# A change to a kernel

A Trainium2 kernel in raw Bass. Each change is traced through the code before it is run; then its result is given, and at the end why.

## The inputs

From the reference program:

~~~python
D_MODEL = 1024
BATCH = 1
SEQ = 256
DEPTH = 2
N_A = DEPTH // 2
N_B = DEPTH - N_A
N_DENSE = (DEPTH + 1) // 2
N_MOE = DEPTH // 2
LA_HEADS = 8
LA_DK = 128
LA_DV = 128
QK_W = LA_HEADS * LA_DK
V_W = LA_HEADS * LA_DV
QKV_W = 2 * QK_W + V_W
A_PROJ_W = QKV_W + V_W + 2 * LA_HEADS
CONV_W = 4
CHUNK = 64
SW_HEADS = 16
SW_KV_HEADS = 4
SW_GROUP = SW_HEADS // SW_KV_HEADS
SW_HD = 64
Q_W = SW_HEADS * SW_HD
KV_W = SW_KV_HEADS * SW_HD
WINDOW = 128
BLOCK = 128
N_BUCKETS = 32
MAX_DIST = 128
D_FF = 3584
N_EXPERTS = 8
TOP_K = 2
EPS = 1e-6
NEG_INF = -1e30
kernel_name = "yoco_gdn_swa_sink_moe"
_drawn_inputs = setup_inputs
def setup_inputs(seed: int = 0) -> dict:
    key = jax.random.key(seed)
    ks = iter(jax.random.split(key, 32))
    D = D_MODEL
    def nrm(shape, scale):
        return jax.random.normal(next(ks), shape, jnp.float32) * scale
    def gain(shape):
        return 1.0 + nrm(shape, 0.02)
    x = nrm((BATCH, SEQ, D), 1.0)
    a_norm = gain((N_A, D))
    a_w_in = nrm((N_A, D, A_PROJ_W), D ** -0.5)
    a_conv = nrm((N_A, CONV_W, QKV_W), CONV_W ** -0.5)
    a_log_decay = jnp.log(jax.random.uniform(next(ks), (N_A, LA_HEADS), jnp.float32, 1.0, 16.0))
    dt = jnp.exp(jax.random.uniform(next(ks), (N_A, LA_HEADS), jnp.float32,
                                    math.log(1e-3), math.log(1e-1)))
    a_dt_bias = dt + jnp.log(-jnp.expm1(-dt))
    a_out_norm = gain((N_A, LA_DV))
    a_w_out = nrm((N_A, V_W, D), V_W ** -0.5)
    kv_norm = gain((D,))
    kv_w = nrm((D, 2 * KV_W), D ** -0.5)
    k_norm = gain((SW_HD,))
    b_norm = gain((N_B, D))
    b_w_q = nrm((N_B, D, Q_W), D ** -0.5)
    q_norm = gain((N_B, SW_HD))
    b_sinks = nrm((N_B, SW_HEADS), 1.0)
    b_w_o = nrm((N_B, Q_W, D), Q_W ** -0.5)
    rel_bias = nrm((N_BUCKETS, SW_HEADS), 0.5)
    ffn_norm = gain((DEPTH, D))
    dense_w_gate = nrm((N_DENSE, D, D_FF), D ** -0.5)
    dense_w_up = nrm((N_DENSE, D, D_FF), D ** -0.5)
    dense_w_down = nrm((N_DENSE, D_FF, D), D_FF ** -0.5)
    moe_router = nrm((N_MOE, D, N_EXPERTS), D ** -0.5)
    moe_w_gate = nrm((N_MOE, N_EXPERTS, D, D_FF), D ** -0.5)
    moe_w_up = nrm((N_MOE, N_EXPERTS, D, D_FF), D ** -0.5)
    moe_w_down = nrm((N_MOE, N_EXPERTS, D_FF, D), D_FF ** -0.5)
    return {"x": x, "a_norm": a_norm, "a_w_in": a_w_in, "a_conv": a_conv,
            "a_log_decay": a_log_decay, "a_dt_bias": a_dt_bias, "a_out_norm": a_out_norm,
            "a_w_out": a_w_out, "kv_norm": kv_norm, "kv_w": kv_w, "k_norm": k_norm,
            "b_norm": b_norm, "b_w_q": b_w_q, "q_norm": q_norm, "b_sinks": b_sinks,
            "b_w_o": b_w_o, "rel_bias": rel_bias, "ffn_norm": ffn_norm,
            "dense_w_gate": dense_w_gate, "dense_w_up": dense_w_up, "dense_w_down": dense_w_down,
            "moe_router": moe_router, "moe_w_gate": moe_w_gate, "moe_w_up": moe_w_up,
            "moe_w_down": moe_w_down}
def setup_inputs(seed=0):
    import zlib
    import numpy as np
    out = dict(_drawn_inputs(seed))
    spreads = {}
    factors = {'k_norm': 4.7, 'b_norm': 5.383, 'q_norm': 8.0, 'b_sinks': 22.081}
    for name, (base, spread) in spreads.items():
        noise = np.random.default_rng([zlib.crc32(name.encode()), seed]).standard_normal(out[name].shape)
        drawn = base * np.exp(spread * noise) if base else spread * noise
        out[name] = __import__('jax').numpy.asarray(drawn.astype(out[name].dtype))
    for name, factor in factors.items():
        out[name] = (out[name] * factor).astype(out[name].dtype)
    return out
~~~

## The kernel

This version passes the check below. Parts that the changes do not touch are left out, as marked.

~~~python
from contextlib import ExitStack
import concourse.bass as bass
from concourse import mybir
import numpy as np
F32 = mybir.dt.float32
F32R = mybir.dt.float32r
I32 = mybir.dt.int32
U32 = mybir.dt.uint32
ALU = mybir.AluOpType
ACT = mybir.ActivationFunctionType
AX = mybir.AxisListType.X
P = 128
D = 1024
KT = D // P
S = 256
TT = S // P
# ... lines 17 to 19 left out
SW_HEADS, SW_KV, HD = 16, 4, 64
FF = 3584
FS = 512
# ... lines 23 to 31 left out
POW_Q = [9, 10, 12, 13]
# ... lines 33 to 43 left out
U_KV = U_FF + 3 * NSL
U_Q, U_O = U_KV + 1, U_KV + 3
U_MOE = U_KV + 5
def slot_of(n):
    return n % FRONT if n < U_FF else RING[(n - U_FF) % SLOTS]
# ... lines 49 to 114 left out
def build(nc, x, a_norm, a_w_in, a_conv, a_log_decay, a_dt_bias, a_out_norm, a_w_out, kv_norm, kv_w,
# ... lines 116 to 119 left out
    NLEV = (c_levels.shape[1] - D) // P
    c_zero = c_levels[:, NLEV * P:NLEV * P + D]
    with ExitStack() as ctx:
# ... lines 123 to 127 left out
        ring = sb("ring", [P, SLOTS, KT, FS])
        h = sb("h", [P, TT, D])
        BS = TT * D
        hs = sb("hs", [P, BS])
        hnT = sb("hnT", [P, BS])
        cbuf = sb("cbuf", [P, 3, BS])
        zbuf = sb("zbuf", [P, BS])
        xbuf = sb("xbuf", [P, 4, BS])
# ... lines 136 to 150 left out
        bk = [ctx.enter_context(nc.psum_tensor(f"bank{i}", [P, 512], F32)) for i in range(8)]
        bias_dram = nc.dram_tensor("bias_table", (SW_HEADS, FL), F32, kind="Internal")
        rows_dram = nc.dram_tensor("normed_rows", (S + P, D), F32, kind="Internal")
        def C(name, rows=P):
            a, b = at[name]
            return cst[0:rows, a:b]
        ident, ones = C("ident"), C("ones")
# ... lines 158 to 163 left out
        def as_kt(ap):
            return ap.rearrange("p (k t) -> p k t", t=S)
        HNT = as_kt(hnT[:, :])
        HS = hs[:, :].rearrange("p (t d) -> p t d", d=D)
        CONV = cbuf[:, :, :].rearrange("p b (m t) -> p (b m) t", t=S)
        ZT = as_kt(zbuf[:, :])
        R = [as_units(ring[:, 3 + i // 2, 4 * (i % 2):4 * (i % 2) + 4, :].rearrange("p k f -> p (k f)"))
             for i in range(8)]
        X = [as_units(xbuf[:, i, :]) for i in range(4)]
        HSU = as_units(hs[:, :])
        XSQ = xbuf[:, 0, :].rearrange("p (t d) -> p t d", d=D)
        LEV = R[7][:, HEADS:HEADS + NLEV, :]
        STATE = R[7][:, 0:HEADS, :]
        SQ_Q = as_kt(hs[:, :])
        rows1 = hs[0:96, 0:P]
        rows2 = hs[0:43, P:2 * P]
        wba = xbuf[:, 3, 0:KT * 16].rearrange("p (k n) -> p k n", n=16)
        dtb, alog, sinkb = bcv[:, 0:8], bcv[:, 8:16], bcv[:, 16:32]
        def sm(a, n):
            return small[:, a:a + n]
        DXH = as_kt(bufs_r[ZBUF_R][:, :])
        DXL = as_kt(bufs_r[HNT_R][:, :])
        DHT = [bufs_r[XBUF_R + b][:, :].rearrange("p (z i t) -> p z i t", z=2, i=4) for b in range(2)]
        DSG, DPR = (xbuf[:, 3, i * 4 * S:(i + 1) * 4 * S].rearrange("p (b t) -> p b t", b=4) for i in range(2))
        DHB = [bufs_r[i][:, :] for i in (CBUF_R, CBUF_R + 1, CBUF_R + 2, HS_R)]
        KVW = SW_KV * HD
        RBW = xbuf[0:N_BUCKETS + 1, 2, 0:SW_HEADS]
        RBT = xbuf[0:N_BUCKETS + 1, 2, SW_HEADS:SW_HEADS + FL]
        KVNT = as_kt(xbuf[:, 2, :])
# ... lines 193 to 199 stand in the diff
        QT = as_kt(cbuf[:, 1, :])
        PR = [cbuf[:, 2, 0:D].rearrange("p (a k) -> p a k", a=8), cbuf[:, 2, D:2 * D].rearrange("p (a k) -> p a k", a=8),
              cbuf[:, 0, :].rearrange("p (a k) -> p a k", a=8), hnT[:, :].rearrange("p (a k) -> p a k", a=8)]
        PTR = [hs[:, 0:D].rearrange("p (b a q) -> p b a q", b=1, a=8), hs[:, D:2 * D].rearrange("p (b a q) -> p b a q", b=1, a=8),
# ... lines 204 to 217 stand in the diff
                     for i in range(2))
        XF = xbuf[:, 0, KT * WIN:2 * KT * WIN].rearrange("p (k s) -> p k s", s=WIN)
        XH, XL = (bufs_r[XBUF_R][:, i * KT * WIN:(i + 1) * KT * WIN].rearrange("p (k s) -> p k s", s=WIN)
                  for i in range(2))
        MHT = bufs_r[XBUF_R + 1][:, 0:16 * WIN].rearrange("p (b z i s) -> p b z i s", b=2, z=2, i=4)
        MSG, MPR = xbuf[:, 2, 0:FS], xbuf[:, 2, FS:2 * FS]
        OE = [bufs_r[XBUF_R + 2][:, 0:D],
              bufs_r[XBUF_R + 1][:, 8 * WIN:8 * WIN + D]]
        GSLOT = small[:, 344 + 2 * TT * ITEMS:345 + 2 * TT * ITEMS]
        PICK = xbuf[:, 2, D:D + TT * WIN].rearrange("p (t s) -> p t s", t=TT)
        SEL = sel[:, 0:6].rearrange("p (t c) -> p t c", c=3)
        SLOT_ID = sel[:, 6:7]
        XROWS = hs[:, 0:D]
        PICKT = bufs_r[XBUF_R + 2][:, D + 2 * TT * WIN:D + 2 * TT * WIN + S]
        HB = [bufs_r[i][:, :] for i in (CBUF_R, CBUF_R + 1, CBUF_R + 2, ZBUF_R, HNT_R, XBUF_R + 3)]
        EARLY = 4
# ... lines 234 to 240 left out
        pow_in, pow_out = sem("pow_in"), sem("pow_out")
# ... lines 242 to 263 left out
        kv_mm, q_mm, v_ready, q_raw, k_scaled, rq_mm, rq_flipped, kt_tp, kt_ready, qt_tp, qt_ready = (
            sem(n) for n in ("kv_mm", "q_mm", "v_ready", "q_raw", "k_scaled", "rq_mm", "rq_flipped",
                             "kt_tp", "kt_ready", "qt_tp", "qt_ready"))
        sc_mm, sc_ready, mx_ready, ex_ready, pt_tp, pt_ready, av_mm, av_ready = (
            sem(n) for n in ("sc_mm", "sc_ready", "mx_ready", "ex_ready", "pt_tp", "pt_ready", "av_mm", "av_ready"))
        ot_tp, ot_ready, ao_mm, ao_added = (sem(n) for n in ("ot_tp", "ot_ready", "ao_mm", "ao_added"))
# ... lines 270 to 280 left out
        def cols(w, n):
            return w.rearrange("(k p) f -> p k f", p=P)[:, :, n * FS:(n + 1) * FS]
        def rows(w, n):
            return w[n * FS:(n + 1) * FS, :].rearrange("(i p) f -> p i f", p=P)
# ... lines 285 to 305 left out
        def slot_c(s):
            return ring[:, s, :, :]
        def slot_r(s):
            return ring[:, s, :, :].rearrange("p k f -> p (k f)").rearrange("p (i f) -> p i f", f=D)
        def landed(eng, n):
            eng.wait_ge(slot_full[slot_of(n)], 16 * uses(n))
# ... lines 312 to 317 left out
        def moe_landed(eng, item, u):
            n = U_MOE + u
            eng.wait_ge(slot_full[slot_of(n)], 16 * uses(n) + 16 * (UNITS // SLOTS) * item)
# ... lines 321 to 339 left out
        def _(sp):
# ... lines 341 to 346 left out
            for r0, src in ((GA_KV, kv_norm), (GA_B, b_norm[0])):
                sp.dma_start(rows2[r0:r0 + KT, :], src.rearrange("(m p) -> m p", p=P)).then_inc(par_in, 16)
# ... lines 349 to 394 left out
        def _(pool):
            pool.dma_start(rows2[G_ON:G_ON + 1, :], a_out_norm).then_inc(prow_in, 16)
            for r0, src in ((G_Q, q_norm), (G_K, k_norm.rearrange("(a d) -> a d", a=1))):
                for half in range(2):
                    pool.dma_start(rows2[r0:r0 + 1, half * HD:(half + 1) * HD], src).then_inc(prow_in, 16)
            powers = [0]
            def power(ap, by="neg_half"):
                powers[0] += 1
                pool.wait_ge(pow_in, powers[0])
                pool.tensor_tensor(ap, ap, C(by)[:, 0:ap.shape[1]], ALU.pow).then_inc(pow_out, 1)
# ... lines 405 to 411 left out
            pool.memset(xbuf[N_BUCKETS:N_BUCKETS + 1, 2, 0:SW_HEADS], 1.0).then_inc(rb_one, 1)
            pool.dma_start(xbuf[0:N_BUCKETS, 2, 0:SW_HEADS], rel_bias).then_inc(rb_in, 16)
            pool.dma_start(xbuf[0:N_BUCKETS + 1, 2, SW_HEADS:SW_HEADS + FL], c_table).then_inc(rb_in, 16)
# ... lines 415 to 451 left out
        def _(pe):
            def transpose(o, i, k=P):
                return pe.transpose(o, i, C("ident", k)[:, 0:k])
# ... lines 455 to 470 left out
            def tok(t):
                return slice(t * P, (t + 1) * P)
            def quad(b, i):
                return bk[b][:, i * P:(i + 1) * P]
# ... lines 475 to 659 left out
            def w_out(t, n, ks):
                for k in ks:
                    m = pe.matmul(bk[WO_BANK[t][n]][:, :], HNT[:, k, tok(t)], slot_c(slot_of(U_OUT + n))[:, k, :],
                                  start=k == 0, stop=k == KT - 1)
                if ks[-1] == KT - 1:
# ... lines 665 to 668 left out
            w_out(0, 0, range(KT))
            w_out(0, 1, range(4))
            out_tp(1)
            w_out(0, 1, range(4, KT))
            pe.wait_ge(og_ready, 4)
            for n in range(2):
                w_out(1, n, range(KT))
            norm(1)
            def down(m, t):
                j = NSL - 1
                low, high = half_low(m, U_FF), DHB[m % 4]
                for n in range(2):
                    for i2 in range(2):
                        i = 2 * (m % 2) + i2
                        hh, hl = (DHT[j % 2][:, z, i, t * P:(t + 1) * P] for z in range(2))
                        c = slice(i2 * D + n * FS, i2 * D + (n + 1) * FS)
# ... lines 685 to 690 left out
            for m in range(HALVES - 2):
# ... lines 692 to 694 left out
                if kind == "down":
                    if m % 2 == 0:
                        pe.wait_ge(ht_ready, 4 * (j + 1))
                    for t in range(TT):
                        for n in range(2):
                            for i2 in range(2):
                                i = 2 * (m % 2) + i2
                                hh, hl = (DHT[j % 2][:, z, i, t * P:(t + 1) * P] for z in range(2))
                                c = slice(i2 * D + n * FS, i2 * D + (n + 1) * FS)
# ... lines 704 to 707 left out
                else:
                    q = kind == "up"
                    for i in range(4):
# ... lines 711 to 713 left out
                        for k4 in range(4):
# ... lines 715 to 717 left out
                            c = slice(k4 * FS + i * P, k4 * FS + (i + 1) * P)
                            pe.matmul(o, low[:, c], DXH[:, k, :], start=k == 0, stop=False)
                            pe.matmul(o, high[:, c], DXL[:, k, :], start=False, stop=False)
                            ins = pe.matmul(o, high[:, c], DXH[:, k, :], start=False, stop=k == KT - 1)
                ins.then_inc(d_used, 1)
            def rows_tp(t, banks, done):
                for q in range(2):
                    for i in range(4):
                        c = 4 * q + i
                        m = transpose(quad(banks[t][q], i), h[:, t, c * P:(c + 1) * P])
# ... lines 728 to 733 left out
            down(HALVES - 2, 0)
            pe.wait_ge(d_wl, HALVES)
            down(HALVES - 1, 0)
            down(HALVES - 2, 1)
            pe.wait_ge(tb_ready, 1)
# ... lines 739 to 758 stand in the diff
                for g in range(SW_KV):
                    m = transpose(quad(KT_BANK[t], g), KD[:, g, :])
                m.then_inc(kt_tp, 1)
            def query_tp(t, half):
                pe.wait_ge(q_raw, 2 * t + half + 1)
# ... lines 764 to 775 stand in the diff
                per = FS // kw
                pe.wait_ge(qt_ready, b + 1)
                pe.wait_ge(kt_ready, n + 1)
                if b == 3:
                    pe.wait_ge(sc_ready, 3)
                for cc in range(4):
                    for par in range(2):
                        c = 4 * hb + cc
                        rw = slice(par * HD, (par + 1) * HD)
# ... lines 785 to 801 stand in the diff
                    for kb in range(n + 1):
# ... lines 803 to 822 stand in the diff
                for k in range(KT):
# ... lines 824 to 829 stand in the diff
            query(0, 0)
# ... lines 831 to 871 stand in the diff
            pe.wait_ge(mask_ready, 1)
            pe.matmul(bk[1][:, 0:8], C("before"), MASK[:, 0, :], start=True, stop=True)
            pe.matmul(bk[1][:, 8:16], ones, MASK[:, 0, :], start=True, stop=False)
            pe.matmul(bk[1][:, 8:16], C("before"), MASK[:, 1, :], start=False, stop=True)
            pe.matmul(bk[1][:, 16:24], ones, MASK[:, 0, :], start=True, stop=False)
# ... lines 877 to 905 left out
            def combine(item, last):
                pe.wait_ge(m_pte, item + 1)
                pe.wait_ge(m_ht, NSL * item + NSL)
                for n in range(2):
# ... lines 910 to 912 left out
                    for t in range(TT):
                        for z in range(2):
                            ins = pe.matmul(bk[6 - 2 * n + t][:, :], PICKT[0:WIN, t * P:(t + 1) * P],
                                            OE[z][0:WIN, n * FS:(n + 1) * FS], start=z == 0, stop=z == 1)
                        ins.then_inc(m_y, 1)
            def expert(item, pending=False, last=False, zeroth=False):
                pe.wait_ge(m_x, 2 * item + 2)
                for m in range(HALVES):
# ... lines 921 to 924 left out
                    if kind == "down":
# ... lines 926 to 929 left out
                        for i2 in range(2):
                            i = 2 * (m % 2) + i2
                            hh, hl = (MHT[:, j % 2, z, i, :] for z in range(2))
                            for n in range(2):
                                c = slice(i2 * D + n * FS, i2 * D + (n + 1) * FS)
# ... lines 935 to 991 left out
        def _(act):
            count = [0]
            def then(ins):
                count[0] += 1
                ins.then_inc(a_seq, 1)
                act.wait_ge(a_seq, count[0])
# ... lines 998 to 1015 left out
            def as_quad(b):
                return bk[b][:, :].rearrange("p (u c) -> p u c", c=P)
            def quads(g):
                return slice(4 * g, 4 * g + 4)
            for g in (1, 3):
                act.wait_ge(gb_ready, g + 1)
                act.activation(X[1][:, quads(g), :], as_quad(4 + g), ACT.Exp).then_inc(egb_ready, 1)
# ... lines 1023 to 1045 left out
            def turned(lv):
                for g in range(4):
                    act.wait_ge(t_tp, 4 * lv + g + 1)
                    act.activation(R[4][:, quads(g), :], as_quad(g), ACT.Copy).then_inc(t_ready, 1)
# ... lines 1050 to 1060 left out
            for lv in range(1, NLEV):
                for g in range(4):
                    act.wait_ge(y_mm, 4 * (lv - 1) + g + 1)
                    act.activation(X[3][:, quads(g), :], as_quad(g), ACT.Copy).then_inc(y_ready, 1)
# ... lines 1065 to 1071 left out
            for b in range(4):
                act.activation(SQ_Q[:, 2 * b:2 * b + 2, :], CONV[:, 2 * b:2 * b + 2, :], ACT.Square
# ... lines 1074 to 1076 left out
            for half in range(2):
                act.wait_ge(yv_mm, half + 1)
                act.activation(HSU[:, quads(2 * half), :], as_quad(2 * half), ACT.Copy).then_inc(yv_ready, 1)
            for half in range(2):
                act.wait_ge(w_mm, half + 1)
                act.activation(R[6][:, quads(2 * half), :], as_quad(4 + half), ACT.Copy, scale=-1.0
                               ).then_inc(w_ready, 1)
            z_out(13)
            for half in range(2):
                act.wait_ge(o_mm, half + 1)
                act.activation(X[3][:, quads(2 * half), :], as_quad(2 * half), ACT.Square).then_inc(o_sq, 1)
            for half in range(2):
                act.wait_ge(vn_mm, half + 1)
                act.activation(HSU[:, quads(2 * half + 1), :], as_quad(4 + half), ACT.Copy).then_inc(vn_ready, 1)
            z_out(14)
            z_out(15)
            for half in range(2):
                act.wait_ge(o_mm, 2 + half + 1)
                act.activation(X[3][:, quads(2 * half + 1), :], as_quad(1 + 2 * half), ACT.Square).then_inc(o_sq, 1)
            def dense_high(m):
# ... lines 1097 to 1102 left out
                act.activation(DHB[m % 4], half_words(m, U_FF), ACT.Copy).then_inc(d_wh, 1)
# ... lines 1104 to 1107 left out
            for b in range(4):
                act.activation(DXH[:, 2 * b:2 * b + 2, :], HNT[:, 2 * b:2 * b + 2, :], ACT.Copy).then_inc(dx_high, 1)
            for m in range(3, HALVES):
                dense_high(m)
                for j in range(NSL):
                    if m == g_half(j) + 6:
# ... lines 1114 to 1118 left out
                        for i in range(4):
                            act.wait_ge(pr_ready, 4 * j + i + 1)
                            act.activation(DHT[j % 2][:, 0, i, :], DPR[:, i, :], ACT.Copy).then_inc(hh_ready, 1)
            def rows_out(t):
                for q in range(2):
                    act.wait_ge(row_kv, 2 * t + q + 1)
                    for i in range(4):
                        c = 4 * q + i
                        last = act.activation(HNT[:, c, t * P:(t + 1) * P], bk[ROW_BANK[t][q]][:, i * P:(i + 1) * P],
                                              ACT.Copy, scale=gcol[:, GA_B + c:GA_B + c + 1])
                    last.then_inc(row_q, 1)
            def kv_out(t):
                act.wait_ge(kv_mm, t + 1)
                b = bk[KV_BANK[t]]
                act.activation(KSQ, b[:, 0:KVW], ACT.Square)
                act.wait_ge(r_ready, t + 1)
                act.activation(VT[:, t, :], b[:, KVW:2 * KVW], ACT.Copy, scale=sm(194 + t, 1)).then_inc(v_ready, 1)
# ... lines 1136 to 1142 stand in the diff
                act.activation(KTD[:, :, t * P:(t + 1) * P], as_quad(KT_BANK[t]), ACT.Copy,
                               scale=gcol[:, G_K:G_K + 1]).then_inc(kt_ready, 1)
            def soft(b):
                kw = (b // 2 + 1) * P
                x = 64 * (b % 2)
                act.wait_ge(mx_ready, b + 1)
                for a in range(8):
                    act.activation(PR[b][:, a, 0:kw], PR[b][:, a, 0:kw], ACT.Exp,
                                   bias=sm(80 + x + a, 1), accum_out=sm(96 + 8 * (b % 2) + a, 1))
                act.activation(sm(112 + 8 * (b % 2), 8), sm(88 + x, 8), ACT.Exp).then_inc(ex_ready, 1)
            def weights_out(b):
                if b >= 2:
                    act.wait_ge(av_mm, b)
# ... lines 1156 to 1166 stand in the diff
                for i in range(4):
                    last = act.activation(HNT[:, i, t * P:(t + 1) * P], bk[LAST_BANK[t][0]][:, i * P:(i + 1) * P],
                                          ACT.Copy, scale=gcol[:, GA_FF1 + i:GA_FF1 + i + 1])
                last.then_inc(last_ready, 1)
            rows_out(0)
            kv_out(0)
            rows_out(1)
            query_out(0, 0)
            query_out(0, 1)
            keys_out(0)
# ... lines 1177 to 1195 stand in the diff
                if not (first and m < NHB):
# ... lines 1197 to 1204 stand in the diff
            act.activation(sm(2, 2), sm(0, 2), ACT.Exp).then_inc(rt_ea, 1)
            def high_x(item):
                for q in range(2):
                    act.wait_ge(m_xf, 2 * item + q + 1)
                    act.activation(XH[:, 4 * q:4 * q + 4, :], XF[:, 4 * q:4 * q + 4, :], ACT.Copy
                                   ).then_inc(m_xh, 1)
            def high_h(item, j):
# ... lines 1212 to 1214 left out
                act.activation(MHT[:, j % 2, 0, :, :], bk[6][:, 0:4 * WIN].rearrange("p (i s) -> p i s", i=4), ACT.Copy
                               ).then_inc(m_th, 1)
            def pick_t(item, first=False):
# ... lines 1218 to 1220 left out
                act.activation(GSLOT[0:WIN, :], bk[7][0:WIN, S:S + 1], ACT.Copy)
                act.activation(PICKT[0:WIN, :], bk[7][0:WIN, 0:S], ACT.Copy).then_inc(m_pte, 1)
            def start(item, first=False):
                high_x(item)
                pick_t(item, first)
                for m in range(EARLY if first else 0, AHEAD):
                    high_w(item, m, first)
            def expert(item, first=False, last=False, pending=False):
# ... lines 1229 to 1249 left out
                for n in range(2):
                    act.activation(OE[0][0:WIN, n * FS:(n + 1) * FS], bk[n][0:WIN, :], ACT.Copy,
# ... lines 1252 to 1265 left out
        def _(dve):
            count = [0]
            powers = [0]
            def then(ins):
                count[0] += 1
                ins.then_inc(v_seq, 1)
                dve.wait_ge(v_seq, count[0])
# ... lines 1273 to 1276 left out
            def power_start(ap, eps):
                powers[0] += 1
                dve.tensor_scalar(ap, ap, float(eps), None, ALU.add).then_inc(pow_in, 1)
            def power(ap, eps):
                power_start(ap, eps)
                dve.wait_ge(pow_out, powers[0])
# ... lines 1283 to 1313 left out
            def as_quad(b):
                return bk[b][:, :].rearrange("p (u c) -> p u c", c=P)
# ... lines 1316 to 1429 left out
            dve.wait_ge(pow_out, powers[0])
# ... lines 1431 to 1460 left out
            for half in range(2):
                dve.wait_ge(ks_mm, half + 1)
                dve.tensor_copy(STATE[:, 4 * half:4 * half + 4, :], as_quad(1 + 2 * half)).then_inc(st_ready, 1)
            dve.wait_ge(qn_ready, 1)
            def normed(t):
# ... lines 1466 to 1472 left out
                dve.tensor_tensor(ro[:, us], ro[:, us], qn[:, us], ALU.add).then_inc(pow_in, 1)
                dve.wait_ge(pow_out, powers[0])
# ... lines 1475 to 1479 left out
            def gated(t):
                for half in range(2):
                    dve.wait_ge(o_tp, 2 * t + half + 1)
                    dve.wait_ge(z_done, 2 * half + 2)
                    dve.scalar_tensor_tensor(
                        out=HNT[:, 4 * half:4 * half + 4, t * P:(t + 1) * P],
                        in0=as_quad(4 + half if t == 0 else 1 + 2 * half), scalar=gcol[:, G_ON:G_ON + 1],
# ... lines 1487 to 1526 left out
            def row_squares(t, sq, eps):
                then(dve.tensor_tensor_reduce(out=sq, in0=h[:, t, :], in1=h[:, t, :], scale=1.0, scalar=0.0,
                                              op0=ALU.mult, op1=ALU.add, accum_out=sm(192 + t, 1)))
                if eps:
                    then(dve.tensor_scalar(sm(196 + t, 1), sm(192 + t, 1), D * EPS, HD * EPS / D, ALU.add, ALU.mult))
                power_start(sm(192 + t, 1), D * EPS)
            def rows_kv(t):
                for q in range(2):
                    dve.wait_ge(row_tp, 2 * t + q + 1)
                    c = 4 * q
                    dve.tensor_tensor(KVNT[:, c:c + 4, t * P:(t + 1) * P], as_quad(ROW_BANK[t][q]),
                                      bc(gcol[:, GA_KV + c:GA_KV + c + 4], P), ALU.mult).then_inc(row_kv, 1)
            def row_factor(t):
                dve.tensor_scalar(sm(194 + t, 1), sm(192 + t, 1), float(D) ** 0.5, None, ALU.mult).then_inc(r_ready, 1)
            def keys(t):
                rk = sm(SW_KV * t, SW_KV)
                dve.wait_ge(v_ready, t + 1)
                then(dve.tensor_reduce(rk, KSQ.rearrange("p (g d) -> p g d", d=HD), AX, ALU.add))
                powers[0] += 1
                dve.tensor_scalar(rk, rk, sm(196 + t, 1), None, ALU.add).then_inc(pow_in, 1)
                dve.wait_ge(pow_out, powers[0])
                then(dve.tensor_scalar(rk, rk, float(HD) ** 0.5, None, ALU.mult))
                if t == 1:
                    dve.wait_ge(kt_tp, 1)
                for dup in range(2):
                    last = dve.tensor_tensor(
                        KD[:, :, dup * HD:(dup + 1) * HD], bk[KV_BANK[t]][:, 0:KVW].rearrange("p (g d) -> p g d", d=HD),
                        bc(rk, HD), ALU.mult)
                last.then_inc(k_scaled, 1)
            def query_sum(t, half):
# ... lines 1557 to 1573 stand in the diff
                per = FS // kw
                x = 64 * (b % 2)
                dve.wait_ge(sc_mm, b + 1)
                for a in range(8):
                    par, cc = a // 4, a % 4
                    r = 40 + n * SW_HEADS + 8 * hb + 2 * cc + par
                    last = dve.scalar_tensor_tensor(
                        out=PR[b][:, a, 0:kw], in0=bk[SC_BANK[b][par][cc // per]][:, (cc % per) * kw:(cc % per + 1) * kw],
                        scalar=sm(r, 1), in1=BIAS[:, 8 * hb + a, k0:k0 + kw], op0=ALU.mult, op1=ALU.add)
                last.then_inc(sc_ready, 1)
                dve.wait_ge(sc_ready, b + 1)
                if b >= 2:
                    dve.wait_ge(ex_ready, b - 1)
                sk = sinkb.rearrange("p (hb cc par) -> p hb par cc", hb=2, par=2)[:, hb]
                then(dve.tensor_reduce(sm(80 + x, 8), PR[b][:, :, 0:kw], AX, ALU.max))
                mx = sm(80 + x, 8).rearrange("p (a c) -> p a c", c=4)
                then(dve.tensor_tensor(mx, mx, sk, ALU.max))
                then(dve.tensor_tensor(sm(88 + x, 8).rearrange("p (a c) -> p a c", c=4), sk, mx, ALU.subtract))
                dve.tensor_scalar(sm(80 + x, 8), sm(80 + x, 8), -1.0, None, ALU.mult).then_inc(mx_ready, 1)
            def soft_out(b):
                n, hb = b // 2, b % 2
                dve.wait_ge(ex_ready, b + 1)
                den = sm(128 + 8 * (b % 2), 8)
                then(dve.tensor_tensor(den, sm(96 + 8 * (b % 2), 8), sm(112 + 8 * (b % 2), 8), ALU.add))
                then(dve.reciprocal(den, den))
                dve.wait_ge(av_mm, b + 1)
                o = OTOK[:, n, :].rearrange("p (hb cc par d) -> p hb par cc d", hb=2, par=2, d=HD)[:, hb]
                for par in range(2):
                    last = dve.tensor_tensor(
# ... lines 1603 to 1611 stand in the diff
                    last = add_to_h(2 * t + n, t, n)
                last.then_inc(row_ready, 1)
                dve.wait_ge(row_ready, t + 1)
            add_rows(0)
            row_squares(0, ROWSQ, True)
# ... lines 1617 to 1619 left out
            dve.wait_ge(pow_out, powers[0] - 1)
            row_factor(0)
            rows_kv(1)
            keys(0)
            row_factor(1)
            query_sum(0, 0)
# ... lines 1626 to 1645 stand in the diff
            add_out(0, 0).then_inc(ao_added, 1)
# ... lines 1647 to 1655 stand in the diff
            def last_rows(t):
                dve.wait_ge(last_tp, 2 * t + 2)
                dve.tensor_tensor(HNT[:, 4:8, t * P:(t + 1) * P], as_quad(LAST_BANK[t][1]),
                                  bc(gcol[:, GA_FF1 + 4:GA_FF1 + 8], P), ALU.mult).then_inc(last_ready, 1)
            def normed_rows(t):
                dve.wait_ge(pow_out, powers[0])
# ... lines 1662 to 1671 stand in the diff
            row_squares(1, XSQ[:, 1, :], False)
            last_rows(1)
            normed_rows(1)
            dve.wait_ge(rt_mm, 2)
            logits = sm(64, 16).rearrange("p (t e) -> p t e", e=EXPERTS)
            for t in range(TT):
                last = dve.tensor_scalar(logits[:, t, :], bk[LOGIT_BANK][:, 8 * t:8 * t + 8], sm(192 + t, 1), float(D) ** 0.5,
# ... lines 1679 to 1691 left out
            for j in range(2):
                for t in range(TT):
                    last = dve.tensor_scalar(hot[:, j, t, :], C("iota8"), ixf[:, t, j:j + 1], None, ALU.is_equal)
            then(last)
            dve.tensor_tensor(MASK, hot[:, 0], hot[:, 1], ALU.add).then_inc(mask_ready, 1)
            dve.wait_ge(rt_ea, 1)
            then(dve.tensor_scalar(sm(4, 2), sm(2, 2), 1.0, None, ALU.add))
# ... lines 1699 to 1703 left out
            for t in range(TT):
                last = dve.scalar_tensor_tensor(out=GATE[:, t, 0:EXPERTS], in0=hot[:, 1, t, :], scalar=sm(6 + t, 1),
                                                in1=GATE[:, t, 0:EXPERTS], op0=ALU.mult, op1=ALU.add)
# ... lines 1707 to 1709 left out
            dve.reduce_max(sm(8, 1), bk[1][:, 16:24], AX)
            then(dve.tensor_scalar(sm(144, 16), bk[1][:, 0:16], 1.0, None, ALU.add))
            dve.tensor_copy(flag[0:1, 0:1], small[0:1, 8:9])
            then(dve.tensor_tensor(pos, pos, MASK, ALU.mult))
            then(dve.tensor_scalar(sm(144, 16), sm(144, 16), -1.0, None, ALU.add))
            base = C("iota_item").rearrange("p (w e) -> p w e", e=EXPERTS)
# ... lines 1716 to 1723 left out
            then(dve.tensor_copy(sel[:, 0:7], C("select")))
            def pick(item):
                dve.tensor_copy(SEL[:, :, 2:3], GATE[:, :, bass.ds(item, 1)])
                for t in range(TT):
                    last = dve.tensor_scalar(PICK[:, t, :], C("iota_win"), POS[:, t, bass.ds(item, 1)], None,
                                             ALU.is_equal)
                last.then_inc(m_pick, 1)
            def indexed(item):
                dve.wait_ge(m_ix, item)
                missing = small[0:WIN, 8:9]
                dve.tensor_scalar(missing, bk[7][0:WIN, S + 9:S + 10], -1.0, SLOT_ID[0:WIN, :], ALU.add, ALU.mult
                                  ).then_inc(sel_ready, 1)
                dve.wait_ge(sel_ready, item)
                dve.scalar_tensor_tensor(out=rowid[0:WIN, bass.ds(item, 1)], in0=bk[7][0:WIN, S + 8:S + 9], scalar=float(S),
                                         in1=missing, op0=ALU.add, op1=ALU.subtract).then_inc(m_idx, 1)
# ... lines 1739 to 1824 left out
    arrays.update(c_main=main, c_levels=levels, c_table=table)
# ... lines 1826 to 1831 left out
~~~

## The check

Each version is built for the chip and then run in the instruction-level simulator with its race detector on. The run must end, and the outputs must be finite and agree with the reference within bounds. A version can fail by a data race, a semaphore race, a deadlock, NaN or inf, wrong values, a read of memory that it has not written, or a refusal by the build. The simulator fills memory that was never written with NaN and refuses most reads of bytes that still belong to an earlier tile.

## Change 1, to the kernel above

~~~diff
--- before.py
+++ after.py
@@ -193,7 +193,7 @@
         VT = zbuf[:, 0:TT * KVW].rearrange("p (t n) -> p t n", t=TT)
         KD = zbuf[:, TT * KVW:2 * TT * KVW].rearrange("p (g d) -> p g d", g=SW_KV)
         KTD = zbuf[:, 2 * TT * KVW:4 * TT * KVW].rearrange("p (g t) -> p g t", t=S)
-        QSQ = [cbuf[:, 0, i * FS:(i + 1) * FS] for i in range(2)]
+        QSQ = [cbuf[:, 0, 0:FS], cbuf[:, 0, FS:2 * FS], cbuf[:, 0, 0:FS], xbuf[:, 2, D:D + FS]]
         KSQ = cbuf[:, 0, 2 * FS:2 * FS + KVW]
         ROWSQ = xbuf[:, 3, 0:D]
         QTOK = xbuf[:, 3, :].rearrange("p (t n) -> p t n", t=TT)
@@ -204,14 +204,15 @@
                hs[:, :].rearrange("p (b a q) -> p b a q", b=2, a=8), cbuf[:, 2, :].rearrange("p (b a q) -> p b a q", b=2, a=8)]
         BIAS = xbuf[:, 0:2, :].rearrange("p b (a k) -> p (b a) k", k=S)
         OTOK = xbuf[:, 2, :].rearrange("p (t n) -> p t n", t=TT)
-        OT = as_kt(xbuf[:, 3, :])
+        OT = [xbuf[:, 3, t * D:(t + 1) * D].rearrange("p (k q) -> p k q", q=P) for t in range(TT)]
         PT_FILLS = [0, 2, 4, 8, 12]
-        SC_BANK = [[[4], [6]], [[0], [1]], [[0, 1], [4, 6]], [[0, 1], [4, 6]]]
-        PT_BANK = [[4, 6], [5, 2], [3, 5], [3, 5]]
-        AV_BANK = [7, 7, 2, 0]
-        KV_BANK, Q_BANK, QT_BANK = [0, 2], [[1, 4], [3, 5]], [[0, 1], [3, 2]]
-        ROW_BANK, KT_BANK, OT_BANK, AO_BANK = [[4, 5], [6, 7]], [6, 7], [[3, 5], [3, 5]], [[2, 7], [1, 4]]
-        LAST_BANK, LOGIT_BANK = [[6, 7], [2, 3]], 5
+        SC_BANK = [[[4], [6]], [[0], [1]], [[0, 7], [4, 2]], [[0, 7], [4, 2]]]
+        PT_BANK = [[[4, 6]], [[0, 1]], [[3, 5], [3, 5]], [[3, 5], [0, 7]]]
+        AV_BANK = [7, 4, 4, 2]
+        KV_BANK, Q_BANK, QT_BANK = [0, 2], [[1, 4], [3, 5]], [[0, 1], [2, 5]]
+        RQ_BANK = [5, 3, 3, 3]
+        ROW_BANK, KT_BANK, OT_BANK, AO_BANK = [[4, 5], [6, 7]], [6, 7], [[6, 1], [4, 2]], [[6, 1], [3, 5]]
+        LAST_BANK, LOGIT_BANK = [[6, 1], [7, 4]], 0
         ROUTER = small[:, 280:344].rearrange("p (k n) -> p k n", n=EXPERTS)
         MASK = sm(160, 16).rearrange("p (t e) -> p t e", e=EXPERTS)
         POS, GATE = (small[:, 344 + i * TT * ITEMS:344 + (i + 1) * TT * ITEMS].rearrange("p (t e) -> p t e", t=TT)
@@ -739,20 +740,22 @@
             pe.wait_ge(row_ready, 1)
             rows_tp(0, ROW_BANK, row_tp)
             down(HALVES - 1, 1)
-            def kv(t):
+            def kv(t, ks=range(KT)):
                 landed(pe, U_KV)
                 pe.wait_ge(row_kv, 2 * t + 2)
-                for k in range(KT):
+                for k in ks:
                     m = pe.matmul(bk[KV_BANK[t]][:, :], KVNT[:, k, tok(t)], slot_c(slot_of(U_KV))[:, k, :],
                                   start=k == 0, stop=k == KT - 1)
-                m.then_inc(kv_mm, 1)
-            def query(t, half):
+                if ks[-1] == KT - 1:
+                    m.then_inc(kv_mm, 1)
+            def query(t, half, ks=range(KT)):
                 landed(pe, U_Q + half)
                 pe.wait_ge(row_q, 2 * t + 2)
-                for k in range(KT):
+                for k in ks:
                     m = pe.matmul(bk[Q_BANK[t][half]][:, :], HNT[:, k, tok(t)], slot_c(slot_of(U_Q + half))[:, k, :],
                                   start=k == 0, stop=k == KT - 1)
-                m.then_inc(q_mm, 1)
+                if ks[-1] == KT - 1:
+                    m.then_inc(q_mm, 1)
             def keys_tp(t):
                 pe.wait_ge(row_q, 4)
                 pe.wait_ge(k_scaled, t + 1)
@@ -764,12 +767,13 @@
                 for i in range(4):
                     m = transpose(quad(QT_BANK[t][half], i), QTOK[:, t, half * FS + i * P:half * FS + (i + 1) * P])
                 m.then_inc(qt_tp, 1)
-            def flip(t):
-                for half in range(2):
-                    k = 2 * t + half
-                    pe.wait_ge(pow_out, POW_Q[k])
-                    m = pe.matmul(bk[5][:, 8 * half:8 * half + 8], C("flip"), sm(8 + 8 * k, 8), start=True, stop=True)
-                m.then_inc(rq_mm, 1)
+            def flip(t, half):
+                c = 2 * t + half
+                pe.wait_ge(pow_out, POW_Q[c])
+                if c == 3:
+                    pe.wait_ge(rq_flipped, 3)
+                pe.matmul(bk[RQ_BANK[c]][:, 8 * half:8 * half + 8], C("flip"), sm(8 + 8 * c, 8), start=True, stop=True
+                          ).then_inc(rq_mm, 1)
             def scores(b):
                 n, hb = b // 2, b % 2
                 kw = (n + 1) * P
@@ -785,17 +789,19 @@
                         m = pe.matmul(bk[SC_BANK[b][par][cc // per]][:, (cc % per) * kw:(cc % per + 1) * kw],
                                       QT[rw, c, tok(n)], KTD[rw, c // 2, 0:kw], start=True, stop=True)
                 m.then_inc(sc_mm, 1)
+            def weights_tp(b, kb):
+                pe.wait_ge(ex_ready, b + 1)
+                for q in range(2):
+                    if b == 2 and kb == 1:
+                        pe.wait_ge(pt_ready, PT_FILLS[2] + q + 1)
+                    for i in range(4):
+                        m = transpose(quad(PT_BANK[b][kb][q], i), PR[b][:, 4 * q + i, kb * P:(kb + 1) * P])
+                    m.then_inc(pt_tp, 1)
             def weigh(b):
                 n, hb = b // 2, b % 2
-                pe.wait_ge(ex_ready, b + 1)
-                for kb in range(n + 1):
-                    for q in range(2):
-                        if kb == 1:
-                            pe.wait_ge(pt_ready, PT_FILLS[b] + q + 1)
-                        for i in range(4):
-                            m = transpose(quad(PT_BANK[b][q], i), PR[b][:, 4 * q + i, kb * P:(kb + 1) * P])
-                        m.then_inc(pt_tp, 1)
                 pe.wait_ge(pt_ready, PT_FILLS[b + 1])
+                if b == 2:
+                    pe.wait_ge(sc_ready, 4)
                 for a in range(8):
                     par, cc = a // 4, a % 4
                     g = (4 * hb + cc) // 2
@@ -803,20 +809,20 @@
                         m = pe.matmul(bk[AV_BANK[b]][:, a * HD:(a + 1) * HD], PTR[b][:, kb, a, :],
                                       VT[:, kb, g * HD:(g + 1) * HD], start=kb == 0, stop=kb == n)
                 m.then_inc(av_mm, 1)
-            def out_rows_tp(t):
-                pe.wait_ge(av_ready, 2 * t + 2)
-                for half in range(2):
-                    for i in range(4):
-                        c = 4 * half + i
-                        m = transpose(quad(OT_BANK[t][half], i), OTOK[:, t, c * P:(c + 1) * P])
-                    m.then_inc(ot_tp, 1)
-            def project_out(t, n):
+            def out_rows_tp(t, half):
+                pe.wait_ge(av_ready, 2 * t + half + 1)
+                for i in range(4):
+                    c = 4 * half + i
+                    m = transpose(quad(OT_BANK[t][half], i), OTOK[:, t, c * P:(c + 1) * P])
+                m.then_inc(ot_tp, 1)
+            def project_out(t, n, half):
                 landed(pe, U_O + n)
-                pe.wait_ge(ot_ready, 2 * t + 2)
-                for k in range(KT):
-                    m = pe.matmul(bk[AO_BANK[t][n]][:, :], OT[:, k, tok(t)], slot_c(slot_of(U_O + n))[:, k, :],
+                pe.wait_ge(ot_ready, 2 * t + half + 1)
+                for k in range(4 * half, 4 * half + 4):
+                    m = pe.matmul(bk[AO_BANK[t][n]][:, :], OT[t][:, k, :], slot_c(slot_of(U_O + n))[:, k, :],
                                   start=k == 0, stop=k == KT - 1)
-                m.then_inc(ao_mm, 1)
+                if half == 1:
+                    m.then_inc(ao_mm, 1)
             def route(t):
                 pe.wait_ge(rt_in, 16)
                 pe.wait_ge(last_ready, 2 * t + 2)
@@ -824,6 +830,7 @@
                     m = pe.matmul(bk[LOGIT_BANK][:, 8 * t:8 * t + 8], HNT[:, k, tok(t)], ROUTER[:, k, :],
                                   start=k == 0, stop=k == KT - 1)
                 m.then_inc(rt_mm, 1)
+            early, late = range(KT // 2), range(KT // 2, KT)
             kv(0)
             pe.wait_ge(row_ready, 2)
             rows_tp(1, ROW_BANK, row_tp)
@@ -831,41 +838,53 @@
             query(0, 1)
             keys_tp(0)
             query_tp(0, 0)
-            kv(1)
+            kv(1, early)
             query_tp(0, 1)
-            flip(0)
+            flip(0, 0)
+            flip(0, 1)
             scores(0)
-            query(1, 0)
+            kv(1, late)
             scores(1)
+            pe.wait_ge(rq_flipped, 2)
+            query(1, 0, early)
+            weights_tp(0, 0)
+            query(1, 0, late)
+            weigh(0)
+            weights_tp(1, 0)
+            query(1, 1, early)
+            weigh(1)
+            pe.wait_ge(av_ready, 1)
             keys_tp(1)
-            pe.wait_ge(rq_flipped, 1)
-            query(1, 1)
-            pe.wait_ge(kt_ready, 2)
-            weigh(0)
-            pe.wait_ge(av_ready, 1)
-            pe.wait_ge(q_raw, 4)
-            weigh(1)
             query_tp(1, 0)
+            flip(1, 0)
+            out_rows_tp(0, 0)
+            out_rows_tp(0, 1)
             scores(2)
-            flip(1)
+            query(1, 1, late)
+            project_out(0, 0, 0)
             query_tp(1, 1)
-            pe.wait_ge(rq_flipped, 2)
-            pe.wait_ge(qt_ready, 3)
-            out_rows_tp(0)
-            pe.wait_ge(qt_ready, 4)
-            project_out(0, 0)
+            project_out(0, 0, 1)
+            flip(1, 1)
             scores(3)
-            project_out(0, 1)
-            pe.wait_ge(ao_added, 1)
+            pe.wait_ge(rq_flipped, 4)
+            weights_tp(2, 0)
+            project_out(0, 1, 0)
+            weights_tp(2, 1)
+            project_out(0, 1, 1)
             weigh(2)
-            weigh(3)
+            weights_tp(3, 0)
+            weights_tp(3, 1)
+            out_rows_tp(1, 0)
             pe.wait_ge(ao_added, 2)
             rows_tp(0, LAST_BANK, last_tp)
-            out_rows_tp(1)
-            project_out(1, 0)
-            pe.wait_ge(ot_ready, 4)
+            pe.wait_ge(pt_ready, PT_FILLS[4])
+            project_out(1, 0, 0)
+            weigh(3)
+            project_out(1, 1, 0)
+            out_rows_tp(1, 1)
             route(0)
-            project_out(1, 1)
+            project_out(1, 0, 1)
+            project_out(1, 1, 1)
             pe.wait_ge(last_row, 1)
             rows_tp(1, LAST_BANK, last_tp)
             route(1)
@@ -1136,7 +1155,7 @@
             def query_out(t, half):
                 act.wait_ge(q_mm, 2 * t + half + 1)
                 b = bk[Q_BANK[t][half]]
-                act.activation(QSQ[half], b[:, :], ACT.Square)
+                act.activation(QSQ[2 * t + half], b[:, :], ACT.Square)
                 act.activation(QTOK[:, t, half * FS:(half + 1) * FS], b[:, :], ACT.Copy).then_inc(q_raw, 1)
             def keys_out(t):
                 act.wait_ge(kt_tp, t + 1)
@@ -1156,11 +1175,11 @@
                 for f in range(PT_FILLS[b], PT_FILLS[b + 1]):
                     kb, q = (f - PT_FILLS[b]) // 2, f % 2
                     act.wait_ge(pt_tp, f + 1)
-                    act.activation(PTR[b][:, kb, 4 * q:4 * q + 4, :], as_quad(PT_BANK[b][q]), ACT.Copy
+                    act.activation(PTR[b][:, kb, 4 * q:4 * q + 4, :], as_quad(PT_BANK[b][kb][q]), ACT.Copy
                                    ).then_inc(pt_ready, 1)
-            def out_rows(t):
-                act.wait_ge(ot_tp, 2 * t + 1)
-                act.activation(OT[:, 0:4, t * P:(t + 1) * P][:, :, ::-1], as_quad(OT_BANK[t][0]), ACT.Copy
+            def out_rows(t, half):
+                act.wait_ge(ot_tp, 2 * t + half + 1)
+                act.activation(OT[t][:, 4 * half:4 * half + 4, ::-1], as_quad(OT_BANK[t][half]), ACT.Copy
                                ).then_inc(ot_ready, 1)
             def last_rows(t):
                 act.wait_ge(last_tp, 2 * t + 1)
@@ -1177,19 +1196,19 @@
             act.wait_ge(k_scaled, 1)
             kv_out(1)
             soft(0)
-            act.wait_ge(rq_mm, 1)
+            soft(1)
+            act.wait_ge(rq_mm, 2)
             query_out(1, 0)
+            weights_out(1)
             keys_out(1)
-            soft(1)
+            for half in range(2):
+                out_rows(0, half)
             query_out(1, 1)
-            weights_out(0)
-            weights_out(1)
-            out_rows(0)
             soft(2)
             weights_out(2)
             soft(3)
             weights_out(3)
-            out_rows(1)
+            out_rows(1, 0)
             def high_w(item, m, first=False):
                 if m % 2 == 0:
                     moe_landed(act, item, m // 2)
@@ -1197,8 +1216,9 @@
                     act.wait_ge(m_used, HALVES * item + m - NHB + 1)
                 act.activation(HB[m % NHB], half_words(m, U_MOE), ACT.Copy).then_inc(m_wh, 1)
             last_rows(0)
-            act.wait_ge(av_mm, 4)
             for m in range(EARLY):
+                if m == 2:
+                    act.wait_ge(av_mm, 4)
                 high_w(0, m, True)
             last_rows(1)
             act.wait_ge(rt_ev, 1)
@@ -1557,17 +1577,18 @@
                 k = 2 * t + half
                 dve.wait_ge(q_raw, k + 1)
                 rq = sm(8 + 8 * k, 8)
-                then(dve.tensor_reduce(rq, QSQ[half].rearrange("p (a d) -> p a d", d=HD), AX, ALU.add))
+                then(dve.tensor_reduce(rq, QSQ[k].rearrange("p (a d) -> p a d", d=HD), AX, ALU.add))
                 powers[0] += 1
                 dve.tensor_scalar(rq, rq, sm(196 + t, 1), None, ALU.add).then_inc(pow_in, 1)
             def query_t(t, half):
                 dve.wait_ge(qt_tp, 2 * t + half + 1)
                 dve.tensor_scalar(QT[:, 4 * half:4 * half + 4, t * P:(t + 1) * P][:, :, ::-1], as_quad(QT_BANK[t][half]),
                                   gcol[:, G_Q:G_Q + 1], None, ALU.mult).then_inc(qt_ready, 1)
-            def flipped(t):
-                dve.wait_ge(rq_mm, t + 1)
-                dve.tensor_copy(sm(40 + 16 * t, 16), bk[5][:, 0:16]).then_inc(rq_flipped, 1)
-                dve.wait_ge(rq_flipped, t + 1)
+            def flipped(t, half):
+                c = 2 * t + half
+                dve.wait_ge(rq_mm, c + 1)
+                dve.tensor_copy(sm(40 + 8 * c, 8), bk[RQ_BANK[c]][:, 8 * half:8 * half + 8]).then_inc(rq_flipped, 1)
+                dve.wait_ge(rq_flipped, c + 1)
             def soft_in(b):
                 n, hb = b // 2, b % 2
                 kw, k0 = (n + 1) * P, (1 - n) * P
@@ -1603,9 +1624,13 @@
                         o[:, par], bk[AV_BANK[b]][:, par * FS // 2:(par + 1) * FS // 2].rearrange("p (c d) -> p c d", d=HD),
                         bc(den[:, 4 * par:4 * par + 4], HD), ALU.mult)
                 last.then_inc(av_ready, 1)
-            def out_rows(t):
-                dve.wait_ge(ot_tp, 2 * t + 2)
-                dve.tensor_copy(OT[:, 4:8, t * P:(t + 1) * P][:, :, ::-1], as_quad(OT_BANK[t][1])).then_inc(ot_ready, 1)
+            def weights_out(b):
+                for q in range(2):
+                    dve.wait_ge(pt_tp, PT_FILLS[b] + q + 1)
+                    dve.tensor_copy(PTR[b][:, 0, 4 * q:4 * q + 4, :], as_quad(PT_BANK[b][0][q])).then_inc(pt_ready, 1)
+            def out_rows(t, half):
+                dve.wait_ge(ot_tp, 2 * t + half + 1)
+                dve.tensor_copy(OT[t][:, 4 * half:4 * half + 4, ::-1], as_quad(OT_BANK[t][half])).then_inc(ot_ready, 1)
             def add_rows(t):
                 for n in range(2):
                     dve.wait_ge(d_out, 2 * t + n + 1)
@@ -1626,20 +1651,22 @@
             query_sum(0, 1)
             for half in range(2):
                 query_t(0, half)
-            keys(1)
-            flipped(0)
+            for half in range(2):
+                flipped(0, half)
             dve.wait_ge(bias_in, 64)
             soft_in(0)
             soft_in(1)
+            weights_out(0)
+            keys(1)
             query_sum(1, 0)
-            query_sum(1, 1)
             soft_out(0)
             soft_out(1)
             query_t(1, 0)
-            flipped(1)
+            flipped(1, 0)
+            soft_in(2)
+            query_sum(1, 1)
             query_t(1, 1)
-            soft_in(2)
-            out_rows(0)
+            flipped(1, 1)
             def add_out(t, n):
                 dve.wait_ge(ao_mm, 2 * t + n + 1)
                 return add_to_h(AO_BANK[t][n], t, n)
@@ -1647,9 +1674,6 @@
             soft_in(3)
             add_out(0, 1).then_inc(ao_added, 1)
             dve.wait_ge(ao_added, 2)
-            soft_out(2)
-            soft_out(3)
-            out_rows(1)
             def low_w(item, m):
                 dve.wait_ge(m_wh, HALVES * item + m + 1)
                 dve.tensor_tensor(half_low(m, U_MOE), half_words(m, U_MOE), HB[m % NHB], ALU.subtract).then_inc(m_wl, 1)
@@ -1662,10 +1686,15 @@
                 dve.tensor_scalar(HS[:, t, :], h[:, t, :], sm(192 + t, 1), float(D) ** 0.5, ALU.mult, ALU.mult
                                   ).then_inc(hs_ready, 1)
             row_squares(0, XSQ[:, 0, :], False)
+            soft_out(2)
             last_rows(0)
             normed_rows(0)
-            for m in range(EARLY):
-                low_w(0, m)
+            low_w(0, 0)
+            low_w(0, 1)
+            soft_out(3)
+            low_w(0, 2)
+            out_rows(1, 1)
+            low_w(0, 3)
             add_out(1, 0)
             add_out(1, 1).then_inc(last_row, 1)
             dve.wait_ge(last_row, 1)
~~~

### Trace

1. Hunks in order.
- `QSQ` becomes four views; entry 2 repeats `cbuf[:, 0, 0:FS]`, entry 3 is `xbuf[:, 2, D:D + FS]`.
- `OT` becomes one half of `xbuf[:, 3]` per token tile. The tables `SC_BANK`, `PT_BANK` (now indexed by `kb`), `AV_BANK`, `QT_BANK`, `RQ_BANK`, `OT_BANK`, `AO_BANK`, `LAST_BANK`, `LOGIT_BANK` change.
- PE: `kv`, `query`, `project_out` are split along k; `flip` and `out_rows_tp` go per half; `weights_tp` leaves `weigh`; the order is new.
- ACT: `soft(1)` is earlier, `weights_out(0)` goes away, both `out_rows(0, half)` arrive, the `av_mm` 4 wait moves to `m == 2`.
- DVE: gains `weights_out(0)`, keeps `out_rows(1, 1)`; `keys(1)`, `soft_in(2)`, `soft_out(2)` and `soft_out(3)` move.

2. `QSQ`. `query_out(1, 0)` overwrites `cbuf[:, 0, 0:FS]`, which `query_sum(0, 0)` reads. ACT first waits `rq_mm` 2; `flip(0, 1)` waited `pow_out` 10, which follows both sums. Does `QSQ[3]` hit `KVNT` or `OTOK`? It is written after `q_mm` 4, and PE issued `kv(1, late)` earlier; matmuls complete in program order per the Trainium skill's TensorE page. `OTOK[:, 1]` is first written by `soft_out(2)`, after `query_sum(1, 1)` with its `then`. `soft_in(2)` fills all of `cbuf[:, 0]` (`PR[2]`) before `query_sum(1, 1)`, but that sum reads xbuf; `query_sum(1, 0)` and `keys(1)` precede it on DVE. Clear.

3. `OT[t]` covers `QTOK[:, t]`. `out_rows(0, 0)` waits `ot_tp` 1, and `query_tp(0, 0)` and `(0, 1)` precede it on PE. `OT[1]` waits `ot_tp` 3, after `query_tp(1, 1)`. The reversed slice is over 128 tokens as before, and the matmul reads `OT[t][:, k, :]`.

4. Power numbers: `POW_Q = [9, 10, 12, 13]`. DVE still starts sums 9 and 10, `keys(1)` 11, sums 12 and 13 in that order, so Pool's operands keep their order.

5. Banks, first tile.
- `flip(0, 0)` uses bank 5, last `ROW_BANK[0][1]`, drained through `row_q` and `row_kv`; `flip(0, 1)` uses 3. `query(1, 0, early)` into 3 and `query(1, 1, early)` into 5 follow `pe.wait_ge(rq_flipped, 2)`.
- `kv(1)` stays open in bank 2 across writes to 1, 5, 3, 4 and 6: no second `start` in bank 2.
- `weights_tp(0, 0)` writes 4 and 6, which `soft_in(0)` read; `ex_ready` 1 follows. `weigh(1)` writes 4 after `weigh(0)` waited `pt_ready` 2.
- `weights_tp(1, 0)` writes 0 and 1 after `ex_ready` 2. `keys_tp(1)` writes 7 after `av_ready` 1, so `soft_out(0)` has read it.
- `query_tp(1, 0)` writes 2; `k_scaled` 2 was waited in `keys_tp(1)`, and `keys(1)` itself waited `v_ready` 2, covering both readers.

6. Banks, middle.
- `flip(1, 0)` overwrites 3 after `pow_out` 12, hence after `q_raw` 3.
- `scores(2)` uses 0, 7, 4, 2: 0 by `pt_ready` 4, 7 by `kt_ready` 2, 4 by the `av_ready` 2 wait in `out_rows_tp(0, 1)`, 2 by `qt_ready` 3.
- `query(1, 1, late)` resumes bank 5; nothing between its halves names 5.
- `project_out(0, 0, 0)` writes 6 after `ot_ready` 1, the read of `OT_BANK[0][0]`; bank 1 follows `ot_ready` 2.
- `flip(1, 1)` waits `rq_flipped` 3. `scores(3)` waits `sc_ready` 3 and `qt_ready` 4, the latter also releasing 5. `rq_flipped` 4 releases 3 for `weights_tp(2, 0)`.

7. Banks, end. `weights_tp(2, 1)` reuses 3 and 5 after `pt_ready` 5 and 6. `weigh(2)` takes 4 after `sc_ready` 4, so 0, 7 and 2 are drained as well. `weights_tp(3, 0)` reuses 3/5 after `pt_ready` 8; `weights_tp(3, 1)` uses 0/7, so no inner wait is due. `out_rows_tp(1, 0)` takes 4 after `av_ready` 3; `weigh(3)` uses 2 and `out_rows_tp(1, 1)` takes it after `av_ready` 4. `rows_tp(0, LAST_BANK, ...)` uses 6/1 after `ao_added` 2. `project_out(1, *)` uses 3/5 and `route(0)` uses 0, after `pt_ready` 12. The second tile's 7 and 4 follow `pt_ready` 12 and `ot_ready` 4. `route(1)` starts in bank 0 beside finished logits: the PSUM page says `first_mm` clears bits, not data.

8. Can two incrementers satisfy one wait? `pt_ready` 1–2 come from DVE and 3 up from ACT; fill 2 needs `pt_tp` 3, issued after `weigh(0)` waited `pt_ready` 2. `ot_ready` 3 is ACT's; DVE's waits `ot_tp` 4, produced after PE passed `ot_ready` 3 in `project_out(1, 0, 0)`. Both are ordered.

9. Buffers. `PTR[2]` fills `hs` after `av_mm` 2; `PTR[3]` fills `cbuf[:, 2]` after `av_mm` 3. `PR[3]` in `hnT` is written after `sc_mm` 4, hence after `query(1, 1, late)`; `last_rows` rewrites it after `last_tp`, issued after `weights_tp(3, 1)`. `normed_rows(0)` writes `hs` after `soft_out(2)` waited `av_mm` 3. `high_w(0, 0)` and `(0, 1)` write cbuf 0 and 1 (`PR[2]`, `QT`), whose PE readers precede `last_tp` 1. Halves 2 and 3 write `PTR[3]` and zbuf (`VT`), both read by `weigh(3)`; `act.wait_ge(av_mm, 4)` at `m == 2` covers them. Softmax scratch: `soft(2)` rewrites `sm(96, 8)` after `mx_ready` 3, which follows `soft_out(0)`.

10. Deadlock, front. ACT: `kv_out(1)`, `soft(0)`, `soft(1)`, `query_out(1, 0)` need `kv_mm` 2, `mx_ready` 1 and 2, `q_mm` 3. PE before `query(1, 0, late)` needs `rq_flipped` 2 and `ex_ready` 1, both available. `weigh(0)` needs DVE's `weights_out(0)`, directly after `soft_in(1)`. `weigh(1)` needs ACT `weights_out(1)`, after `query_out(1, 0)`: no cycle. DVE `flipped(1, 0)`, `soft_in(2)`, `query_sum(1, 1)` match PE `flip(1, 0)`, `scores(2)`, `query(1, 1, late)`.

11. Deadlock, end. `add_out(0, 0)` precedes `soft_in(3)` and needs `ao_mm` 1, issued before `scores(3)`. `add_out(0, 1)` needs `project_out(0, 1, 1)`, behind `ex_ready` 3 and `pt_ready` 6, both from ACT. `soft_out(2)` needs `av_mm` 3. `soft_out(3)` follows `low_w(0, 1)`, whose `high_w` needs no `av_mm` 4. `low_w(0, 2)` needs `av_mm` 4, which `weigh(3)` gives without `soft_out(3)`. Then `out_rows(1, 1)` frees `project_out(1, 0, 1)`.
Could expert slots wait on attention output? The load waits and `SLOTS` are left out. `R` indexes slots 3 to 6, so there are at least seven; with seven, expert units 0 and 1 fall on units `U_KV - 2` and `U_KV - 1`, finished dense units.

12. Operands stay legal: DVE reads one PSUM tensor in `weights_out`, the shapes are [128, 4, 128], and Pool gains nothing. No fault was found. The riskiest access is `high_w(0, 2)` over `PTR[3]`, closed by `act.wait_ge(av_mm, 4)`; next is the shared `ot_ready`, closed by step 8. The forecast is a pass, with the residual risk in the unprinted loads.

Verdict before the run: it passes the check (chance of passing: 88 in 100).

### Result

The version passed the check. It also gave the right result on a Trainium2 chip.

## Why change 1 passed

A near version failed with a data race:

~~~text
PsumBankConflict: PSUM bank conflict (core 0): DVE READ(bank5) and the earlier PE WRITE(bank5) both use PSUM bank 5, partitions 0-31, and nothing orders them: the earlier instruction is PE instruction #2531 and engine DVE is only synchronized with PE instructions through #2530.
Prior Instruction I-3471 :  PE Matmult wait:S[pow_out]>=10 out=[dt.float32@bank5_set+8:[[512, 128], [1, 8]]] in=[dt.float32@small_set+16:[[409, 128], [1, 8]], dt.float32@cst_set+256:[[847, 128], [1, 128]]] start_tensor_calc=True stop_tensor_calc=True tile_size=(128, 128) tile_position=(0, 0)  update:S[rq_mm]++1
[cut]
~~~

From that version to this one:

~~~diff
--- before.py
+++ after.py
@@ -194,5 +194,5 @@
         KD = zbuf[:, TT * KVW:2 * TT * KVW].rearrange("p (g d) -> p g d", g=SW_KV)
         KTD = zbuf[:, 2 * TT * KVW:4 * TT * KVW].rearrange("p (g t) -> p g t", t=S)
-        QSQ = [cbuf[:, 0, i * FS:(i + 1) * FS] for i in range(2)]
+        QSQ = [cbuf[:, 0, 0:FS], cbuf[:, 0, FS:2 * FS], cbuf[:, 0, 0:FS], xbuf[:, 2, D:D + FS]]
         KSQ = cbuf[:, 0, 2 * FS:2 * FS + KVW]
         ROWSQ = xbuf[:, 3, 0:D]
@@ -211,5 +211,5 @@
         AV_BANK = [7, 4, 4, 2]
         KV_BANK, Q_BANK, QT_BANK = [0, 2], [[1, 4], [3, 5]], [[0, 1], [2, 5]]
-        RQ_BANK = [5, 5, 3, 3]
+        RQ_BANK = [5, 3, 3, 3]
         ROW_BANK, KT_BANK, OT_BANK, AO_BANK = [[4, 5], [6, 7]], [6, 7], [[6, 1], [4, 2]], [[6, 1], [3, 5]]
         LAST_BANK, LOGIT_BANK = [[6, 1], [7, 4]], 0
@@ -846,4 +846,5 @@
             kv(1, late)
             scores(1)
+            pe.wait_ge(rq_flipped, 2)
             query(1, 0, early)
             weights_tp(0, 0)
@@ -851,5 +852,4 @@
             weigh(0)
             weights_tp(1, 0)
-            pe.wait_ge(rq_flipped, 2)
             query(1, 1, early)
             weigh(1)
@@ -1156,5 +1156,5 @@
                 act.wait_ge(q_mm, 2 * t + half + 1)
                 b = bk[Q_BANK[t][half]]
-                act.activation(QSQ[half], b[:, :], ACT.Square)
+                act.activation(QSQ[2 * t + half], b[:, :], ACT.Square)
                 act.activation(QTOK[:, t, half * FS:(half + 1) * FS], b[:, :], ACT.Copy).then_inc(q_raw, 1)
             def keys_out(t):
@@ -1578,5 +1578,5 @@
                 dve.wait_ge(q_raw, k + 1)
                 rq = sm(8 + 8 * k, 8)
-                then(dve.tensor_reduce(rq, QSQ[half].rearrange("p (a d) -> p a d", d=HD), AX, ALU.add))
+                then(dve.tensor_reduce(rq, QSQ[k].rearrange("p (a d) -> p a d", d=HD), AX, ALU.add))
                 powers[0] += 1
                 dve.tensor_scalar(rq, rq, sm(196 + t, 1), None, ALU.add).then_inc(pow_in, 1)
~~~

The easiest place to break was the split flip. `flip(0, 0)` now increments `rq_mm` itself, so DVE's `flipped(0, 0)` may read its bank at `rq_mm` 1 while PE still runs `flip(0, 1)`.

In the near version `RQ_BANK = [5, 5, 3, 3]`. The message names a PE write at `bank5_set+8` waiting `S[pow_out]>=10`, which is `flip(0, 1)`, and a DVE read of bank 5 synchronized only through the PE instruction before it. The columns differ, but the PSUM page and the checker judge by bank and quadrant. The read is `flipped(0, 0)`, likely.

`RQ_BANK = [5, 3, 3, 3]` keeps the two apart. Because bank 3 is also `Q_BANK[1][0]`, `pe.wait_ge(rq_flipped, 2)` now stands before `query(1, 0, early)`. The second pair shares bank 3, but `flip(1, 1)` waits `rq_flipped` 3 (`if c == 3`). Bank 3's earlier reader, `add_to_h(2 * t + n, t, n)`, is released by `pe.wait_ge(row_ready, 2)`.

The same diff repairs a second hazard, not run: with `QSQ[half]`, ACT's `query_out(1, 1)` would write a part of `cbuf[:, 0]` that `soft_in(2)` fills as `PR[2]`. `QSQ[3]` in `xbuf[:, 2]` avoids that.

The trace in hindsight. The forecast was right. Steps 5 and 6 decided it: they place `flip(0, 0)` in bank 5 and `flip(0, 1)` in bank 3, put both queries behind `rq_flipped` 2 and make `flip(1, 1)` wait `rq_flipped` 3. Step 2 notes that `QSQ[3]` lies in xbuf, clear of `PR[2]`.

Step 5 leaves out who last read bank 3 before `flip(0, 1)`; `row_ready` 2 covers it. It also does not ask what DVE reads while the second flip writes, the very pair that broke the near version. Step 12 ranks `high_w(0, 2)` as riskiest instead. The slot question in step 11 rested on left-out lines; the pass settles it for the simulator, and the chip run gave right values.

To carry over. When one semaphore increment after several matmuls is split into one per matmul, check whether the reader freed by the first increment shares a PSUM bank and quadrant with the next matmul, even at disjoint columns. If a result moves to another bank, check that bank's previous reader and next writer too.
